# A change to a kernel

A Trainium2 kernel in Tile. Each change is traced through the code before it is run; then its result is given, and at the end why.

## The inputs

From the reference program:

~~~python
D_MODEL = 1024
BATCH = 1
SEQ = 1024
DEPTH = 1
RWKV_WIDTH = D_MODEL // 2
RWKV_HEAD = 64
RWKV_HEADS = RWKV_WIDTH // RWKV_HEAD
DECAY_RANK = 64
AAA_RANK = 64
GATE_RANK = 128
RWKV_SPLITS = (RWKV_WIDTH, 2 * RWKV_WIDTH, 3 * RWKV_WIDTH,
               3 * RWKV_WIDTH + DECAY_RANK, 3 * RWKV_WIDTH + DECAY_RANK + AAA_RANK)
N_RWKV_COLS = 3 * RWKV_WIDTH + DECAY_RANK + AAA_RANK + GATE_RANK
LNX_EPS = 64e-5
S5_WIDTH = D_MODEL // 2
S5_GROUP = 16
S5_GROUPS = S5_WIDTH // S5_GROUP
S5_STATE = 64
STEP_MIN = 1e-3
STEP_MAX = 1e-1
N_IN_COLS = N_RWKV_COLS + S5_WIDTH + 2 * D_MODEL
D_FF = 256 * ((8 * D_MODEL // 3 + 255) // 256)
CONV_WIDTH = 3
NORM_EPS = 1e-6
kernel_name = 'hybrid_rwkv7_s5_gated_merge_convffn'
~~~

The reference program's inputs, by name, type and shape:

~~~text
x: float32 [1, 1024, 1024]
norm_mix_pre: float32 [1, 1024]
norm_mix_post: float32 [1, 1024]
norm_ffn_pre: float32 [1, 1024]
norm_ffn_post: float32 [1, 1024]
w_in: float32 [1, 1024, 4352]
b_gate: float32 [1, 2048]
rwkv_shift_mu: float32 [1, 1792]
rwkv_w0: float32 [1, 512]
rwkv_w2: float32 [1, 64, 512]
rwkv_a0: float32 [1, 512]
rwkv_a2: float32 [1, 64, 512]
rwkv_g2: float32 [1, 128, 512]
rwkv_k_k: float32 [1, 512]
rwkv_k_a: float32 [1, 512]
rwkv_r_k: float32 [1, 8, 64]
rwkv_lnx_w: float32 [1, 512]
rwkv_lnx_b: float32 [1, 512]
s5_a_re: float32 [1, 32, 64]
s5_a_im: float32 [1, 32, 64]
s5_b_re: float32 [1, 32, 64, 16]
s5_b_im: float32 [1, 32, 64, 16]
s5_c_re: float32 [1, 32, 16, 64]
s5_c_im: float32 [1, 32, 16, 64]
s5_d: float32 [1, 512]
s5_log_step: float32 [1, 32]
s5_w_glu: float32 [1, 512, 512]
s5_b_glu: float32 [1, 512]
w_branch_rwkv: float32 [1, 512, 1024]
w_branch_s5: float32 [1, 512, 1024]
w_out: float32 [1, 1024, 1024]
ffn_w_up: float32 [1, 1024, 5632]
ffn_conv_w: float32 [1, 3, 5632]
ffn_conv_b: float32 [1, 5632]
ffn_w_down: float32 [1, 2816, 1024]
~~~

## The kernel

This version passes the check below. Parts that the changes do not touch are left out, as marked.

~~~python
import math
from contextlib import ExitStack
import numpy as np
import concourse.bass as bass
import concourse.tile as tile
from concourse import mybir
F32 = mybir.dt.float32
F32R = mybir.dt.float32r
I32 = mybir.dt.int32
AF = mybir.ActivationFunctionType
ALU = mybir.AluOpType
AX = mybir.AxisListType
PSUM = bass.MemoryType.PSUM
# ... lines 14 to 21 left out
HALF = (slice(0, 64), slice(64, 128))
# ... lines 23 to 59 left out
class Kern:
# ... lines 61 to 68 left out
    def nm(self, s):
        self.n += 1
        return f"{s}_{self.n}"
# ... lines 72 to 78 left out
        return self.ps.tile([128, 1024], F32, tag="mm", name=self.nm("mm"), bufs=2)
# ... lines 80 to 83 left out
        return self.ps.tile([128, 512], F32, tag="gm", name=self.nm("gm"), bufs=self.ngm)
    def rp(self, shape=(128, 512)):
        return self.ps.tile(list(shape), F32, tag="rp", name=self.nm("rp"), bufs=2)
    def chp(self, par=None):
        tag = "ch" if par is None else f"ch{par}"
        return self.ps.tile([128, 512], F32, tag=tag, name=self.nm("ch"), bufs=2)
    def cz(self):
        return [self.psx.tile([128, 512], F32, tag=f"cz{k}", name=self.nm("cz"), bufs=2) for k in range(2)]
# ... lines 92 to 96 left out
    def cst(self, name):
        o, n = CST[name]
        return self.csts[:, o:o + n]
    def rsqrt(self, x, n, tag):
        nc = self.nc
        V = nc.vector
# ... lines 103 to 129 left out
    def mm3_steps(self, ps, w, wk, xh, xl):
        wh, wl = w
        n = len(xh)
        for k in range(n):
# ... lines 134 to 137 left out
            mm = self.nc.tensor.matmul
# ... lines 139 to 145 left out
    def drive(self, lanes):
        lanes = [[prio, gen, 0.0] for prio, gen in lanes]
        while lanes:
            for lane in lanes:
                prio, gen, ready = lane
                if self.fill and not self.pause and self.credit < 0:
                    continue
                if ready() if callable(ready) else ready <= self.now:
                    with self.tc.high_priority(prio):
                        r = next(gen, None)
                    if r is None:
                        lanes.remove(lane)
                    else:
                        self.now += r[0]
                        self.credit -= PACE * r[0] * (r[2] if len(r) > 2 else 1)
                        lane[2] = r[1] if callable(r[1]) else self.now + r[1]
                    break
            else:
                if not self.background():
                    t = [x[2] for x in lanes if not callable(x[2])]
                    assert t, "no lane can run"
                    self.now = min(t)
# ... lines 168 to 180 left out
    def split(self, hi, lo, x, eng=None):
        self.nc.scalar.copy(hi, x)
        (eng or self.nc.vector).tensor_tensor(lo, x, hi.bitcast(F32), ALU.subtract)
    def split_half(self, hi, lo, x, eng=None):
        self.nc.scalar.mul(hi, x, 0.5)
        self.nc.vector.scalar_tensor_tensor(lo, x, 0.5, hi.bitcast(F32), ALU.mult, ALU.subtract)
    def hsplit(self, x, k, hp, half=False, eng=None):
        hi = hp.tile([128, 512], F32R, tag=f"hh{k}", name=self.nm("hh"), bufs=1)
        lo = hp.tile([128, 512], F32R, tag=f"hl{k}", name=self.nm("hl"), bufs=1)
# ... lines 190 to 195 left out
    def tm(self):
# ... lines 197 to 213 left out
    def setup(self):
# ... lines 215 to 222 left out
        self.last = self.const.tile([128, 14], F32, name="last")
# ... lines 224 to 240 left out
    def s5_setup(self):
        nc, V = self.nc, self.nc.vector
# ... lines 243 to 245 left out
        with self.tc.tile_pool(name="s5tmp", bufs=1) as pool:
# ... lines 247 to 308 left out
            rr = tt(rho, rlo, ALU.add)
# ... lines 310 to 352 left out
            def halves(top, bot, name):
                y = c.tile([128, 32], F32, name=name)
                for (x, sg), sl in ((top, slice(0, 64)), (bot, slice(64, 128))):
                    V.tensor_scalar(y[sl], x[sl], float(sg), None, ALU.mult)
# ... lines 357 to 371 left out
            for w in (1, 2, 4):
                br = ar[:, w:w + 1, :].to_broadcast([128, w, 32])
                bi = ai[:, w:w + 1, :].to_broadcast([128, w, 32])
# ... lines 375 to 395 left out
    def s5_load(self, b):
        g8 = slice(b * 8, b * 8 + 8)
        self.s5w[b] = []
        for n, j in (("s5_b", 0), ("s5_b", 1), ("s5_c", 0), ("s5_c", 1)):
            t = self.s5c.tile([128, 8, 16], F32, tag=f"{n}{j}", name=self.nm(n), bufs=2)
            self.nc.sync.dma_start(t, self.a[n][j, :, g8, :])
            self.s5w[b].append(t)
    def s5_tables(self, b, d):
        nc, V, G, A = self.nc, self.nc.vector, self.nc.gpsimd, self.nc.scalar
        s, a = self.s5, self.a
        g8 = slice(b * 8, b * 8 + 8)
        mm = nc.tensor.matmul
        def bc_c(x):
            return x[:, g8].unsqueeze(2).to_broadcast([128, 8, 16])
# ... lines 410 to 423 left out
        for t, x, p in ((w, bw, s["ar"]), (wt, bx, s["ai"])):
            V.tensor_tensor(t.rearrange("p g j c -> p j g c"), x.unsqueeze(1).to_broadcast([128, 8, 8, 16]),
                            p[:, 0:8, g8].unsqueeze(3).to_broadcast([128, 8, 8, 16]), ALU.mult)
# ... lines 427 to 430 left out
        def tab(eng, t, x, q, j0):
            eng.tensor_tensor(t[:, :, j0:9, :].rearrange("p g j c -> p j g c"), x.unsqueeze(1).to_broadcast([128, 9 - j0, 8, 16]),
                              q[:, j0:9, g8].unsqueeze(3).to_broadcast([128, 9 - j0, 8, 16]), ALU.mult)
# ... lines 434 to 442 left out
        ps = self.chk().rearrange("p (g n) -> p g n", n=128)
        for g in range(8):
            nc.tensor.transpose(ps[:, g], w[:, g], self.cst("ident"))
        A.copy(wT[:, :, 0:2, :], ps.rearrange("p g (a n) -> p g a n", n=64))
# ... lines 447 to 450 left out
        ps = self.chk().rearrange("p (g n) -> p g n", n=128)
        for g in range(8):
            mm(ps[0:16, g], bb[:, g, :], ca[:, g, 0:8, :], start=g % 4 == 0, stop=True, skip_group_check=True)
        A.copy(kpad[:, :, 7:15, :], ps[0:16].rearrange("p g (j c) -> p g j c", c=16))
        dg = self.s5p.tile([16, 8, 16], F32, tag="dg", name=self.nm("dg"))
        o, _ = CST["ident"]
        V.tensor_tensor(dg, self.csts[0:16, o:o + 16].unsqueeze(1).to_broadcast([16, 8, 16]),
                        s["d"][:, g8].unsqueeze(2).to_broadcast([16, 8, 16]), ALU.mult)
# ... lines 459 to 463 left out
        nrow = self.cst("nrow").unsqueeze(1).to_broadcast([128, 8, 128])
        def bc_n(x):
            return x[:, g8].unsqueeze(2).to_broadcast([128, 8, 128])
# ... lines 467 to 474 left out
        A.activation(sn, ph, AF.Sin, scale=SIN_SCALE)
        A.activation(cs, cs, AF.Sin, bias=self.hpi, scale=-SIN_SCALE)
        d.update(ca=ca, cb=cb, cs=cs, sn=sn, toep=toep, wT=wT)
        yield 1.8, T_TRIG
    def s5_batch(self, b, d, ys):
        nc, V, G, A = self.nc, self.nc.vector, self.nc.gpsimd, self.nc.scalar
        s = self.s5
        mm = nc.tensor.matmul
# ... lines 483 to 489 left out
        for p, o in ((p1, 0), (p2, 1)):
            for g in range(8):
                mm(p[:, g], wT[:, g, o:o + 2, :], u8[:, g, :], start=g % 4 == 0, stop=True, skip_group_check=True)
# ... lines 493 to 496 left out
        for g in range(8):
            gg = b * 8 + g
            V.tensor_tensor_scan(z[:, g, 1:128], s["rho"][:, gg:gg + 1].to_broadcast([128, 127]),
# ... lines 500 to 504 left out
        ps = self.chk().rearrange("p (g n) -> p g n", n=128)
        for g in range(8):
            mm(ps[:, g], toep[:, g], u8[:, g, :], start=g % 4 == 0, stop=False, skip_group_check=True)
            mm(ps[:, g], ca[:, g, 1:9, :], z[:, g, :], start=False, stop=False, skip_group_check=True)
            mm(ps[:, g], cb[:, g, 1:9, :], rot[:, g, :], start=False, stop=True, skip_group_check=True)
        A.copy(y8, ps)
        nc.sync.dma_start(ys.rearrange("j c g n -> (j c) g n"), y8)
        yield 5.4, 0
    def rwkv_setup(self):
        nc = self.nc
        self.S = self.rk.tile([128, 4, 64], F32, name="S")
        nc.gpsimd.memset(self.S, 0.0)
        self.rkb = self.rk.tile([128, 4, 128], F32, name="rkb")
        for p in range(4):
            nc.vector.tensor_scalar(self.rkb[:, p], self.cst("ones_bd"), self.vec("r_k", p), None, ALU.mult)
    def tg(self, tag, bufs, shape=(128, 512), dt=F32, pool=None):
        return (pool or self.rk).tile(list(shape), dt, tag=tag, name=self.nm(tag), bufs=bufs)
    def rwkv_tiles(self, d, g, th):
        pool = self.rk if g else self.rka
        d["ar"] = self.tg("ar", 1, (128, 2, 8, 128), pool=pool)
# ... lines 525 to 533 stand in the diff
        ident = self.cst("ident")
        def c64(x):
            return x.rearrange("p (c t) -> p c t", t=64)
        def ld(src):
            t = self.tg("ld", NLD)
            nc.sync.dma_start(t, src[:, o])
            return t
        L = []
        for u in range(2):
            p = 2 * g + u
            ar, bk = d["ar"][:, u], d["bk"][:, u]
            gf = d["gr"][:, u].rearrange("p c h t -> p (c h t)")
            e = dict(p=p, ar=ar, bk=bk, ar0=ar[:, :, 0:64], ar1=ar[:, :, 64:128], bk0=bk[:, :, 0:64], bk1=bk[:, :, 64:128],
# ... lines 547 to 556 stand in the diff
                mm(e["st"][:, tb], e["kk"][:, tb * 128:(tb + 1) * 128], self.cst("ones_bd")[:, 0:128:64], start=tb == 0,
                   stop=True, skip_group_check=True)
        for u, e in enumerate(L):
            p, tz = e["p"], e["tz"]
            y = self.small.tile([128, 8], F32, tag="sv", name=self.nm("sv"), bufs=2)
            V.tensor_scalar(y, e["st"].rearrange("p a b -> p (a b)"), 1e-24, None, ALU.max)
            V.reciprocal(y, y)
            V.tensor_tensor_scan(tz, self.cst("smask"), tz, 0.0, ALU.mult, ALU.add)
            G.memset(e["pe"][:, :, 0:1], 1.0)
            A.activation(e["pe"][:, :, 1:65], c64(tz), AF.Exp, scale=-0.5 * CDEC)
            A.activation(tz, tz, AF.Exp, scale=0.5 * CDEC)
            A.copy(c64(e["yb"]), y.unsqueeze(2).to_broadcast([128, 8, 64]))
            A.copy(pt[:, :, p], e["pe"][:, :, 64])
# ... lines 570 to 573 left out
        yield 0.6, T_KN, 1.5
        for e in L:
            e["kb"] = self.rp()
            for tb in range(4):
                nc.tensor.transpose(e["kb"][:, tb * 128:(tb + 1) * 128], e["yb"][:, tb * 128:(tb + 1) * 128], ident)
        for e in L:
# ... lines 580 to 585 left out
        yield 0.9, T_BK
        gm = self.cst("gmask").unsqueeze(1).to_broadcast([128, 4, 128])
        for u, e in enumerate(L):
            bk, ar = e["bk"], e["ar"]
            for q in range(2):
                ps = [x.rearrange("p (c t) -> p c t", t=128) for x in self.cz()]
                for c in range(4 * q, 4 * q + 4):
                    for k in range(2):
                        for h, sl in enumerate(HALF):
                            mm(ps[h][HALF[h ^ k], c % 4], bk[sl, c, 64 * k:64 * k + 64], ar[sl, c], start=c % 4 == 0,
                               stop=True, skip_group_check=True)
                for h in range(2):
                    V.tensor_tensor(d["gr"][:, u, 4 * q:4 * q + 4, h], ps[h], gm, ALU.mult)
            if u:
# ... lines 600 to 678 stand in the diff
                for c in range(8):
                    for h in range(2):
                        mm(p[u][hi[h], 0, c], d["gr"][lo[h], u, c, h, 32:64], xz[lo[h], u, c], start=c == 0, **kw)
        for p, xz in zip(P, Z):
            for u in range(2):
                for h in range(2):
                    A.copy(xz[hi[h], u], p[u][hi[h], 0])
        yield 1.6, T_LV
        for d, p, xz in zip(ds, P, Z):
            for u in range(2):
                for c in range(8):
                    for h in range(2):
                        mm(p[u][lo[h], 1, c], xz[hi[h], u, c], d["gr"][hi[h], u, c, h, 32:64], start=c == 0, **kw)
        for d, p in zip(ds, P):
            for u in range(2):
# ... lines 694 to 699 stand in the diff
        kw = dict(stop=True, skip_group_check=True)
        for g, d in enumerate(ds):
            V, gr, bkn = d["V"], d["gr"], d["bkn"]
            for u in range(2):
                j = 2 * g + u
                for h, own in enumerate(HALF):
                    sl = HALF[1 - h]
                    mm(z[0][own, 0, j], gr[sl, u, c, h, 0:64], V[sl, c, u], start=j == 0, **kw)
                    mm(z[1][sl, 0, j], gr[sl, u, c, h, 64:128], V[sl, c, u], start=j == 0, **kw)
# ... lines 709 to 715 stand in the diff
        self.yn = self.tg("mt", 1, (128, 2, 1024)).rearrange("p g (c u h i) -> p g c u h i", c=4, u=2, h=2)
        kw = dict(start=False, stop=True, skip_group_check=True)
        J = [(2 * g + u, u, d) for g, d in enumerate(ds) for u in range(2)]
        for c in range(8):
            z = self.z.pop(c)
            for j, u, d in J:
                for k in (1, 0):
                    for h, sl in enumerate(HALF):
                        mm(z[k][HALF[h ^ k], 0, j], d["ar"][sl, u, c, 64 * k:64 * k + 64], S[sl, j], **kw)
            p1 = self.small.tile([128, 4, 64], F32, tag="p1", name=self.nm("p1"), bufs=1)
            A.copy(p1, z[0][:, 0])
            yield 0.85, T_CH, 1.4
            for j, u, d in J:
                for h, sl in enumerate(HALF):
                    mm(z[1][sl, 1, j], d["gr"][sl, u, c, h, 0:64], p1[sl, j], **kw)
            U = self.small.tile([128, 4, 64], F32, tag="U", name=self.nm("U"), bufs=1)
            V.tensor_copy(U, z[1][:, 1])
            if c < 7:
                self.chain_v(ds, c + 1)
            yield 1.5, T_CH
            for j, u, d in J:
                for h, sl in enumerate(HALF):
                    mm(z[0][sl, 1, j], d["bkn"][sl, u, c, h], U[sl, j], **kw)
            for j, u, d in J:
                for h, sl in enumerate(HALF):
                    mm(z[1][HALF[1 - h], 0, j], d["gr"][sl, u, c, h, 64:128], U[sl, j], **kw)
            V.tensor_tensor(S, S, z[0][:, 1], ALU.add)
            V.tensor_tensor(S, S, pt[:, c].unsqueeze(2).to_broadcast([128, 4, 64]), ALU.mult)
# ... lines 744 to 750 stand in the diff
        for g in range(2):
            yn = self.yn[:, g].rearrange("p c u h i -> p (c u h) i")
            mean = self.small.tile([128, 16], F32, tag="lm", name=self.nm("lm"), bufs=2)
            V.tensor_reduce(mean, yn, AX.X, ALU.add)
            V.tensor_scalar(mean, mean, 1.0 / 64, None, ALU.mult)
            V.tensor_tensor(yn, yn, mean.unsqueeze(2).to_broadcast([128, 16, 64]), ALU.subtract)
            var = self.small.tile([128, 16], F32, tag="lv", name=self.nm("lv"), bufs=2)
            for j in range(2):
                sq = self.tg("ld", NLD, (128, 8, 64))
                A.activation(sq, yn[:, 8 * j:8 * j + 8], AF.Square)
# ... lines 761 to 763 left out
            V.tensor_tensor(yn, yn, y.unsqueeze(2).to_broadcast([128, 16, 64]), ALU.mult)
        yield 0, latency
        for g, d in enumerate(ds):
            ps = [self.rp((128, 4, 128)) for u in range(2)]
            for u in range(2):
                for c in range(4):
                    nc.tensor.transpose(ps[u][:, c], self.yn[:, g, c, u], self.cst("ident"))
            for u in range(2):
                p = 2 * g + u
                y1 = self.tg("ld", NLD)
                A.activation(y1, ps[u].rearrange("p c t -> p (c t)"), AF.Identity, bias=self.vec("lnx_b", p),
                             scale=self.vec("lnx_w", p))
                for src, op in ((d["bv"][u], ALU.add), (self.TG[p][:, o], ALU.mult)):
                    t = self.tg("ld", NLD)
# ... lines 778 to 781 left out
    def inproj(self, *jobs):
        ws = [self.load_w(self.a["w_in"][mt]) for mt, _ in jobs]
        for th in range(2):
            for w, (_, use) in zip(ws, jobs):
                ps = self.gmp()
                yield from self.mm3_steps(ps, w, 0, [h[0] for h in self.h[th]], [h[1] for h in self.h[th]])
                use(th, ps)
    def load_x(self, th, pool):
        xs = []
        for k in range(NK):
            x = pool.tile([128, 512], F32, name=self.nm("x"), tag="x", bufs=16)
            self.nc.sync.dma_start(x, self.a["x"][k * 128:k * 128 + 128, th * 512:th * 512 + 512])
            xs.append(x)
        return xs
    def norm(self, th, xs, pool):
# ... lines 797 to 811 left out
        nc.scalar.copy(rbc, bc)
        h = []
        for k in range(NK):
            nc.vector.scalar_tensor_tensor(xs[k], xs[k], self.vec("g_mix_pre", k), rbc, ALU.mult, ALU.mult)
            h.append(self.hsplit(xs[k], k, self.hp[th], eng=nc.gpsimd if k % 2 else nc.vector))
        self.h[th] = h
        yield 1.7, 5.0
    def shifted(self, ps, mt, th):
        V = self.nc.vector
        y = self.ev()
        mu = self.vec("mu", mt)
        self.nc.scalar.activation(y, ps, AF.Identity, scale=self.mu1[:, mt:mt + 1])
        V.scalar_tensor_tensor(y[:, 1:512], ps[:, 0:511], mu, y[:, 1:512], ALU.mult, ALU.add)
        if th == 0:
            V.tensor_copy(self.last[:, mt:mt + 1], ps[:, 511:512])
        else:
            V.scalar_tensor_tensor(y[:, 0:1], self.last[:, mt:mt + 1], mu, y[:, 0:1], ALU.mult, ALU.add)
        return y
    def shifted_into(self, xs, mt):
        nc = self.nc
        def use(th, ps):
            y = self.shifted(ps, mt, th)
            if mt == 12:
# ... lines 835 to 838 left out
            xs.append((self.lx(), self.lx()))
            self.split(*xs[-1], y)
        return use
    def lowrank(self, xs, js):
        nc = self.nc
        for j, hb, dst in js:
            w = self.load_w(self.a["w_lr"][j])
            for th in range(2):
                for p in range(4):
                    ps = self.gmp()
                    yield from self.mm3_steps(ps, w, p, [xs[th][0]], [xs[th][1]])
                    t = self.ev()
                    if hb is None:
                        nc.scalar.copy(t, ps)
# ... lines 853 to 857 left out
    def rkv(self, p):
        for mt in (4 + p, p, 8 + p):
            def use(th, ps):
                y = self.shifted(ps, mt, th)
                self.nc.sync.dma_start(self.RKV[mt][:, th * 512:th * 512 + 512], y)
            yield from self.inproj((mt, use))
    def mix_in(self):
        def mixed(a, b, n):
            for i, c in enumerate(a):
# ... lines 867 to 871 left out
            yield from b
        self.load_u8(self.stored)
        xs = [[], []]
        yield from self.inproj((12, self.shifted_into(xs[0], 12)))
        yield from mixed(self.rkv(0), self.lowrank(xs[0], ((0, "w0", self.TZ), (1, "a0", self.TA))), 3)
        yield from self.inproj((13, self.shifted_into(xs[1], 13)))
        yield from mixed(self.rkv(1), self.lowrank(xs[1], ((2, None, self.TG),)), 4)
        self.mixed_in = True
        for p in (2, 3):
            yield from self.rkv(p)
    def gate_tiles(self, *ms):
# ... lines 883 to 886 left out
        yield from self.inproj(*((18 + m, lambda th, ps, m=m: use(m, th, ps)) for m in ms))
# ... lines 888 to 890 left out
    def s5_in(self, pool):
        w = [self.load_w(self.a["w_in"][14 + b], pool=pool if b > 1 else None) for b in range(4)]
        for th in range(2):
# ... lines 894 to 899 left out
            for b in range(4):
                next(steps[b], None)
                y = self.ev((128, 8, 64))
                self.nc.scalar.copy(y.rearrange("p i n -> p n i"), ps[b].rearrange("p (n j) -> p n j", j=8)[:, :, ::-1])
# ... lines 904 to 918 left out
    def s5_split(self, hi, lo, y):
        r = [x.rearrange("p (n j) -> p n j", j=8) for x in (hi, lo)]
        self.nc.scalar.copy(r[0], y)
        self.nc.vector.tensor_tensor(r[1], y, r[0].bitcast(F32), ALU.subtract)
    def glu_tile(self, m, xs, t, y, to):
        nc = self.nc
        w = self.load_w(self.a["w_glu"][m])
        ps = self.gmp()
        yield from self.mm3_steps(ps, w, 0, [x[0] for x in xs], [x[1] for x in xs])
        t3 = t.rearrange("p (n j) -> p n j", j=8)
        nc.scalar.activation(t, ps, AF.Tanh, bias=self.hb["b_glu"][:, m:m + 1], scale=0.5)
        nc.vector.scalar_tensor_tensor(t3, t3, 1.0, y(), ALU.add, ALU.mult)
        self.split_half(*to, t)
    def gate(self, j, m, th, br, t, out):
# ... lines 933 to 935 left out
        ps = self.gmp()
        yield from self.mm3_steps(ps, w, 0, [b[0] for b in br], [b[1] for b in br])
        nc.vector.scalar_tensor_tensor(out, t, 1.0, ps, ALU.add, ALU.mult)
    def merge_load(self):
        if self.outs >= 2 and not self.yr:
            for k in range(4):
                self.yr.append(self.tg("ld", NLD))
# ... lines 943 to 946 left out
    def merge(self, mg):
# ... lines 948 to 961 left out
        first = []
        for i in range(NK + MGAP):
            if i < NK:
                first.append(self.hp[1].tile([128, 512], F32, tag=f"h{'lh'[i // 4]}{i % 4}", name=self.nm("hl"), bufs=1))
# ... lines 966 to 988 left out
    def merge_s5(self, first):
        s8 = (128, 8, 64)
        slots, xs = self.slots, self.xs5
        br = []
        for m in range(4):
            br.append(slots("eb", m))
            yield from self.glu_tile(m, xs, self.et(), lambda: self.s5_y(self.et(s8), m, 1), br[m])
        for m in range(NK):
            if m == 0 and not self.chained:
                self.pause = True
            self.mark = True
            yield 0
            self.mark = False
            first.append(self.early.tile([128, 512], F32, tag=f"ex{m}", name=self.nm("e"), bufs=1))
            yield from self.gate(1, m, 1, br, self.et(), first[m])
# ... lines 1004 to 1018 left out
    def post_norm(self, src, ss, th, gain, resid, store, squares=None):
# ... lines 1020 to 1083 left out
    def prep_t(self, j):
        V = self.nc.vector
# ... lines 1086 to 1090 left out
        for n in range(4):
# ... lines 1092 to 1095 left out
            hi, lo = [self.topp.tile([128, 512], F32R, tag=f"{c}{n}{j}", name=self.nm("t"), bufs=1) for c in "hl"]
# ... lines 1097 to 1102 left out
        nc.scalar.activation(y, ps, AF.Identity, bias=self.vec("cb", i), scale=self.vec("cw2", i))
# ... lines 1104 to 1113 left out
        ps = self.gmp()
        yield from self.mm3_steps(ps, w, 0, [h[0] for h in self.h[th]], [h[1] for h in self.h[th]])
# ... lines 1116 to 1127 left out
    def fast_weights(self, i, a1):
        nc, V, hp = self.nc, self.nc.vector, self.hp[1]
        L, R = slice(0, 512), slice(512, 1024)
# ... lines 1131 to 1150 left out
    def product(self, ps, w, xs, first):
        (wh, wl), o = w
        mm = self.nc.tensor.matmul
# ... lines 1154 to 1158 left out
    def fast_up(self, begun):
        V, A = self.nc.vector, self.nc.scalar
# ... lines 1161 to 1181 left out
        def first(i, d):
# ... lines 1183 to 1202 left out
        for i in range(i0, FT):
# ... lines 1204 to 1213 left out
            last = d
# ... lines 1215 to 1220 left out
    def down(self, dq0, dqf, dqt, dqa, dqs, dqb):
        nc, V, A = self.nc, self.nc.vector, self.nc.scalar
        mm = nc.tensor.matmul
# ... lines 1224 to 1299 left out
        def product(prep, ps, first, evict, between=lambda g: None):
            for g in range(ng):
# ... lines 1302 to 1306 left out
                for q, m in qm:
                    step(op, q, m, ps[m], first and g == 0 and q == 0, g == ng - 1 and q == n - 1)
# ... lines 1309 to 1319 left out
        def resid(th):
            xs = []
            for m in range(0, NK, 2):
                t = cache("T" if th == 0 else "A", (0, 1, 3, 4)[m // 2])
                for q in range(2):
                    x = t[:, q * 512:q * 512 + 512]
                    nc.sync.dma_start(x, self.X1[(m + q) * 128:(m + q) * 128 + 128, th * 512:th * 512 + 512])
                    xs.append(x)
# ... lines 1328 to 1337 left out
        def keep1(m):
            f[0][m] = ft(f"p{m}")
            A.copy(f[0][m], b[m])
# ... lines 1341 to 1343 left out
        def keep2(m):
            f[1][m] = ft(f"q{m}")
            A.copy(f[1][m], b[m])
        def c22(m):
            y = f[1][4 + m] = ft(f"r{m}")
            A.copy(y, b[m])
            add(y, y, x[m])
        def c21(m):
            y = f[0][4 + m] = ft(f"s{m}")
            A.copy(y, b[m])
            squares(0, y)
            squares(1, f[1][4 + m])
        def c12(m):
# ... lines 1357 to 1359 left out
            else:
                last.append(acc[1])
                acc[1] = None
                squares(1, f[1][m])
        def middle(g):
# ... lines 1365 to 1369 left out
            elif g == 1:
# ... lines 1371 to 1373 left out
                A.copy(d["bc"], bc)
# ... lines 1375 to 1377 left out
        d, last = {}, []
# ... lines 1379 to 1386 left out
        self.sumsq(ss, last[0], True)
# ... lines 1388 to 1392 left out
    def build(self):
        tc, nc = self.tc, self.nc
        with tc.tile_pool(name="const", bufs=1) as self.const, tc.tile_pool(name="small", bufs=1) as self.small, \
                tc.tile_pool(name="dram", bufs=1, space=DRAM) as self.dram:
            def dr(n, shape=(128, T)):
                return self.dram.tile(list(shape), F32, name=n)
# ... lines 1399 to 1410 left out
            with tc.manual_schedule(engines={mybir.EngineType.PE}), \
                    tc.tile_pool(name="pad", bufs=1, side="right") as pad:
                self.nc.gpsimd.memset(pad.tile([128, 8], F32, name="pad"), 0.0)
                with tc.tile_pool(name="hp0", bufs=1, side="right") as hp0, \
                        tc.tile_pool(name="hp1", bufs=1, side="right") as hp1, ExitStack() as tops:
                    self.hp = (hp0, hp1)
                    with ExitStack() as low:
# ... lines 1418 to 1423 left out
                        with tc.tile_pool(name="work2", bufs=NT2B) as self.work:
                            self.mix_out(mx)
                        self.early_stack.close()
                        self.topp = tops.enter_context(tc.tile_pool(name="topp", bufs=1, side="right"))
# ... lines 1428 to 1430 left out
                        self.fill, self.fill_prio = [self.first_units(0)], 0
                        self.drive([(HP2, self.mid_norms(1, mx))])
                        self.drain()
                        for j, _ in enumerate(self.parts(self.first_units(1), 4)):
# ... lines 1435 to 1439 left out
                    with tc.tile_pool(name="upz", bufs=1) as upz, tc.tile_pool(name="ups", bufs=1) as ups, \
                            tc.tile_pool(name="upr", bufs=1) as upr, tc.tile_pool(name="upy", bufs=1) as upy:
# ... lines 1442 to 1444 left out
                with ExitStack() as st:
                    def pool(n, **k):
                        return st.enter_context(tc.tile_pool(name=n, bufs=1, **k))
# ... lines 1448 to 1451 left out
    def parts(self, gen, n):
        for i, _ in enumerate(gen):
            if i % (16 * NFIRST // n) == 0:
                yield
    def mix_out(self, mx):
        mg = []
        merge = self.merge_rk(self.first, mg)
        with self.tc.high_priority(HPW):
            next(merge)
        self.fill += [merge, self.outproj(1, mg, mx)]
        self.drive([(HP2, self.mid_norms(0, self.mx0))])
        self.drain()
    def front_half(self):
# ... lines 1465 to 1468 left out
        self.mark, self.chained = False, False
        self.s5_in_done, self.stored, self.mixed_in, self.open = -1, None, False, 0
        with tc.tile_pool(name="lxp", bufs=4) as self.lxp, tc.tile_pool(name="s5c", bufs=1) as self.s5c, \
                tc.tile_pool(name="u8p", bufs=1) as u8p, tc.tile_pool(name="eva", bufs=NEVA) as self.evp, \
                tc.tile_pool(name="psx", bufs=1, space=PSUM) as self.psx:
            self.ps, self.ngm = self.psx, 4
            self.u8 = [u8p.tile([128, 8, 128], F32, name=f"u8_{b}") for b in range(4)]
            with tc.tile_pool(name="xp", bufs=1) as xp:
                with tc.high_priority(HPN):
# ... lines 1478 to 1484 left out
                    xs.append(self.load_x(1, xp))
                self.fill = [self.s5_in(xp), self.mix_in()] + [self.gate_tiles(m) for m in range(14)] + [
                    self.merge_loads(), self.gate_tiles(14, 15)]
                self.outs, self.yr = 0, []
                self.drive([(HPN, self.norm(1, xs[1], xp))])
                self.drain(lambda: self.stored == 3)
                with tc.high_priority(HP):
                    self.s5_setup()
            with tc.tile_pool(name="s5p", bufs=1) as self.s5p:
                self.s5d = [{} for _ in range(4)]
                self.tabs = self.s5_done = -1
                self.drive([(HP, self.s5_lane()), (HP, self.tab_lane())])
                self.drain(lambda: self.mixed_in and not self.open)
        self.early_stack = ExitStack()
        self.rka = self.early_stack.enter_context(tc.tile_pool(name="rka", bufs=1, side="right"))
        with tc.tile_pool(name="rk", bufs=1) as self.rk, tc.tile_pool(name="evb", bufs=NEV) as self.evp, \
                tc.tile_pool(name="psy", bufs=1, space=PSUM) as self.psx:
# ... lines 1502 to 1511 stand in the diff
            yield 0, lambda: self.s5_in_done >= b and self.tabs >= b
            yield from self.s5_batch(b, self.s5d[b], self.YU[b])
            self.s5_done = b
    def tab_lane(self):
        for b in range(4):
            yield 0, lambda: self.s5_done >= b - 2
            yield from self.s5_tables(b, self.s5d[b])
# ... lines 1519 to 1553 stand in the diff
            yield 0, lambda: self.chains > th
            out = self.rwkv_out(self.ds[th], th, T_LE if th else T_LN)
# ... lines 1556 to 1574 stand in the diff
NWL = 4
NWF = 2
NEV = 3
NFIRST = 4
DGROUPS = ((0, 1), (2, 3), (10,), (4, 5), (6, 7), (8, 9))
OUTORD = ((0, 1, 2, 3, 4, 5, 6, 7), (4, 5, 6, 7, 0, 1, 2, 3))
NT2C = 7
NSET = 3
NSB = 2
NT4 = 8
# ... lines 1585 to 1589 left out
HP, HP2 = 100000, 200000
# ... lines 1591 to 1593 left out
_INS = ("x", "w_in", "vec", "cst", "w_lr", "w_glu", "w_br", "w_out", "w_up", "w_down",
        "s5_a", "s5_ls", "s5_b", "s5_c", "s5_d")
def _layout(i):
# ... lines 1597 to 1617 left out
    return {
        "x": np.ascontiguousarray(f["x"].T), "w_in": tiles(f["w_in"]), "vec": np.ascontiguousarray(vec),
        "cst": _constants(), "w_lr": lr, "w_glu": tiles(f["s5_w_glu"]),
# ... lines 1621 to 1628 left out
def kernel(**inputs):
    import concourse.bacc as _bacc
    from concourse.bass_utils import run_bass_kernel_spmd as _run
# ... lines 1632 to 1643 left out
~~~

## The check

Each version is built for the chip and then run in the instruction-level simulator with its race detector on. The run must end, and the outputs must be finite and agree with the reference within bounds. A version can fail by a data race, a semaphore race, a deadlock, NaN or inf, wrong values, a read of memory that it has not written, or a refusal by the build. The simulator fills memory that was never written with NaN and refuses most reads of bytes that still belong to an earlier tile. Tile gives a tile its slot at its first write; tiles of one tag take their slots in the order in which the code first writes them, while other ready work may be reordered; a deadlock over slots is found when the kernel is built.

## Change 1, to the kernel above

~~~diff
--- before.py
+++ after.py
@@ -525,9 +525,9 @@
         d["bk"] = self.tg(f"bk{g}", 1, (128, 2, 8, 128), pool=self.rka)
         d["gr"] = self.tg("gr", 1, (128, 2, 8, 2, 128), pool=pool)
         d["V"] = self.tg(f"V{g}", 1, (128, 8, 2, 64))
-        d["md"] = self.dram.tile([2, 2, 16, 32, 32], F32, tag="md", name=self.nm("md"), bufs=3)
+        d["md"] = self.md[th][g]
         d["bv"] = self.dram.tile([2, 128, 512], F32, tag="bv", name=self.nm("bv"), bufs=3)
-    def rwkv_front(self, d, g, th, pt):
+    def rwkv_front(self, d, g, th, pt, start):
         nc, V, G, A = self.nc, self.nc.vector, self.nc.gpsimd, self.nc.scalar
         mm = nc.tensor.matmul
         o = slice(th * 512, th * 512 + 512)
@@ -547,10 +547,13 @@
                      kk=gf[:, 0:512], yb=gf[:, 512:1024], pe=gf[:, 1024:1544].rearrange("p (c t) -> p c t", t=65))
             L.append(e)
             e["k"], e["ta"], e["tz"] = (ld(x) for x in (self.RKV[4 + p], self.TA[p], self.TZ[p]))
+        yield 0, start
+        for e in L:
+            p = e["p"]
             G.tensor_scalar(e["bk1"], c64(e["ta"]), self.ka_h[:, p:p + 1], self.ka_1[:, p:p + 1], ALU.mult, ALU.add)
             G.tensor_tensor(e["bk1"], e["bk1"], c64(e["k"]), ALU.mult)
             A.activation(e["kk"], e["k"], AF.Square, scale=self.vec("k_k", p))
-        yield 0, T_LD
+        yield 0, T_SQ
         for e in L:
             e["st"] = self.rp((128, 4, 2))
             for tb in range(4):
@@ -600,79 +603,81 @@
                 for f in L:
                     f["pb"] = self.rp()
                     mm(f["pb"], self.rkb[:, f["p"]], f["r"], start=True, stop=True)
-            for blk in range(2):
-                for h in range(2):
-                    q = 64 * h + 32 * blk
-                    nc.gpsimd.dma_start(d["md"][u, blk].rearrange("(c h) q t -> h q c t", h=2)[h],
-                                        d["gr"][q:q + 32, u, :, h, 32 * blk:32 * blk + 32])
-            yield (2.2, T_GR) if u == 0 else (4.0, T_NT)
+            if u:
+                for blk in range(2):
+                    for h in range(2):
+                        q = 64 * h + 32 * blk
+                        nc.gpsimd.dma_start(d["md"][blk].rearrange("(e h) q t -> h q e t", h=2)[h],
+                                            d["gr"][q:q + 32, :, :, h, 32 * blk:32 * blk + 32].rearrange("p u c t -> p (u c) t"))
+            else:
+                self.masked += 1
+            yield (2.2, T_GR) if u == 0 else (3.0, T_NF)
         for u, e in enumerate(L):
             V.tensor_tensor(e["r"], e["pb"], e["v"], ALU.mult)
             nc.gpsimd.dma_start(d["bv"][u], e["r"])
         d["v"] = [e["v"] for e in L]
-    def rwkv_nat(self, d):
+    def rwkv_nat(self, d, last):
         A = self.nc.scalar
         mm = self.nc.tensor.matmul
         ident = self.cst("ident")
         nat = [[x.rearrange("p (c t) -> p c t", t=64) for x in self.cz()] for u in range(2)]
-        pv = [self.rp((128, 8, 64)) for u in range(2)]
+        pv = [self.rp((128, 8, 64)) for u in range(1 if last else 2)]
         for u in range(2):
             for c in range(8):
                 for k in range(2):
                     for h, sl in enumerate(HALF):
                         mm(nat[u][h][HALF[h ^ k], c], d["bk"][sl, u, c, 64 * k:64 * k + 64], ident[sl, sl], start=c == 0,
                            stop=True, skip_group_check=True)
-            for c in range(8):
-                for h, sl in enumerate(HALF):
-                    mm(pv[u][HALF[1 - h], c], d["v"][u][sl, 64 * c:64 * c + 64], ident[sl, sl], start=c == 0, stop=True,
-                       skip_group_check=True)
+            if u == 0 or not last:
+                self.nat_v(d, u, pv[u])
         d["bkn"] = d["bk"].rearrange("p u c (h i) -> p u c h i", h=2)
         for u in range(2):
             for h in range(2):
                 A.copy(d["bkn"][:, u, :, h], nat[u][h])
-            A.copy(d["V"][:, :, u], pv[u])
-        return pv[1]
-    def rwkv_inv(self, d):
-        nc, V, A = self.nc, self.nc.vector, self.nc.scalar
-        mt = self.tg("mt", 1, (128, 2, 1024))
-        x = self.tg("x", 1, (128, 2, 8, 32), pool=self.rka)
-        for rr in range(4):
-            nc.gpsimd.dma_start(mt[32 * rr:32 * rr + 32], d["md"].rearrange("u b c q t -> (b c) u (q t)"))
-        mt = mt.rearrange("p u (q t) -> p u q t", t=32)
-        xi = self.cst("xinit").rearrange("p (s t) -> p s t", t=32)
-        for u in range(2):
-            V.tensor_tensor(x[:, u], xi[:, :, 0:1].to_broadcast([128, 8, 32]), mt[:, u, 0:1].to_broadcast([128, 8, 32]), ALU.mult)
-        V.tensor_tensor(x, x, xi.unsqueeze(1).to_broadcast([128, 2, 8, 32]), ALU.add)
+    def nat_v(self, d, u, ps):
+        for c in range(8):
+            for h, sl in enumerate(HALF):
+                self.nc.tensor.matmul(ps[HALF[1 - h], c], d["v"][u][sl, 64 * c:64 * c + 64], self.cst("ident")[sl, sl],
+                                      start=c == 0, stop=True, skip_group_check=True)
+        self.nc.scalar.copy(d["V"][:, :, u], ps)
+    def rwkv_inv(self, ds, th):
+        nc, V = self.nc, self.nc.vector
+        mt = self.tg("mt", 1, (128, 2048))[:, 0:1024]
+        x = self.tg("x", 1, (128, 1024), pool=self.rka)
+        nc.gpsimd.memset(x, 0.0)
+        nc.gpsimd.memset(x[:, 0:1024:33], 1.0)
+        nc.gpsimd.dma_start(mt, self.md[th].rearrange("g b e q t -> (g b e) (q t)"))
+        mt, x2 = (t.rearrange("p (q t) -> p q t", t=32) for t in (mt, x))
+        V.tensor_copy(x2[:, 0, 1:32], mt[:, 0, 1:32])
         for q in range(1, 31):
-            ns, m = q // 4 + 1, 31 - q
+            n, m = q + 1, 31 - q
             tm = self.tg("tm", 1, (128, 256), pool=self.rka)
-            tv = tm[:, :2 * ns * m].rearrange("p (u s t) -> p u s t", t=m, u=2)
-            V.tensor_tensor(tv, x[:, :, 0:ns, q:q + 1].to_broadcast([128, 2, ns, m]),
-                            mt[:, :, q:q + 1, q + 1:32].to_broadcast([128, 2, ns, m]), ALU.mult)
-            V.tensor_tensor(x[:, :, 0:ns, q + 1:32], x[:, :, 0:ns, q + 1:32], tv, ALU.add)
-        xds = self.dram.tile([32, 2, 8, 4, 32], F32, tag="xd", name=self.nm("xd"), bufs=2)
-        for rr in range(4):
-            nc.gpsimd.dma_start(xds.rearrange("p u s r t -> p (u s) r t")[:, :, rr],
-                                x[32 * rr:32 * rr + 32].rearrange("p u s t -> p (u s) t"))
-        for u in range(2):
+            tv = tm[:, :n * m].rearrange("p (s t) -> p s t", t=m)
+            V.tensor_tensor(tv, x2[:, 0:n, q:q + 1].to_broadcast([128, n, m]),
+                            mt[:, q:q + 1, q + 1:32].to_broadcast([128, n, m]), ALU.mult)
+            V.tensor_tensor(x2[:, 0:n, q + 1:32], x2[:, 0:n, q + 1:32], tv, ALU.add)
+        xds = self.dram.tile([2, 2, 32, 32, 32], F32, tag="xd", name=self.nm("xd"), bufs=2)
+        nc.gpsimd.dma_start(xds.rearrange("g b e s t -> (g b e) (s t)"), x)
+        for g, d in enumerate(ds):
             for blk in range(2):
-                xd = xds[16 * blk:16 * blk + 16, u].rearrange("(c h) s r t -> h (s r) c t", h=2)
                 for h in range(2):
                     o = 64 * h + 32 * blk
-                    nc.gpsimd.dma_start(d["gr"][o:o + 32, u, :, h, 32 * blk:32 * blk + 32], xd[h])
-    def rwkv_level(self, ds, tie):
+                    nc.gpsimd.dma_start(d["gr"][o:o + 32, :, :, h, 32 * blk:32 * blk + 32].rearrange("p u c t -> p (u c) t"),
+                                        xds[g, blk].rearrange("(e h) s t -> h s e t", h=2)[h])
+    def rwkv_level(self, ds):
         A, V = self.nc.scalar, self.nc.vector
         mm = self.nc.tensor.matmul
-        P = [[x.rearrange("p (k c t) -> p k c t", k=2, t=32) for x in y] for y in (self.cz(), (self.rp(), self.rp()))]
+        P = [[x.rearrange("p (k c t) -> p k c t", k=2, t=32) for x in y] for y in (self.cz(), self.cz())]
         lo, hi = (slice(0, 32), slice(64, 96)), (slice(32, 64), slice(96, 128))
+        tie = self.rp((128, 8, 64))
+        self.nat_v(ds[1], 1, tie)
         Z = [self.tg("ld", NLD).rearrange("p (u c t) -> p u c t", u=2, t=32) for _ in ds]
         for d, xz in zip(ds, Z):
             A.copy(xz[:, :, 0, 0:1], tie[:, 0:2, 0:1])
-            for u in range(2):
-                for h in range(2):
-                    V.transpose(xz[lo[h], u], d["gr"][lo[h], u, :, h, 0:32])
-        self.chain_v(ds, 0)
-        yield 1.0, T_LT
+            for h in range(2):
+                V.transpose(xz[lo[h]].rearrange("p u c t -> p (u c) t"),
+                            d["gr"][lo[h], :, :, h, 0:32].rearrange("p u c t -> p (u c) t"))
+        yield 0.4, T_LT
         kw = dict(stop=True, skip_group_check=True)
         for d, p, xz in zip(ds, P, Z):
             for u in range(2):
@@ -694,6 +699,8 @@
                 for h in range(2):
                     A.copy(d["gr"][lo[h], u, :, h, 32:64], p[u][lo[h], 1])
         yield 1.6, T_LV
+        self.chain_v(ds, 0)
+        yield 0.6, 0
     def chain_v(self, ds, c):
         mm = self.nc.tensor.matmul
         z = self.z[c] = [x.rearrange("p (n j i) -> p n j i", j=4, i=64) for x in self.cz()]
@@ -709,7 +716,7 @@
                 for h, own in enumerate(HALF):
                     sl = HALF[1 - h]
                     mm(z[0][own, 1, j], bkn[sl, u, c, h], V[sl, c, u], start=False, **kw)
-    def rwkv_chain(self, ds, pt):
+    def rwkv_chain(self, ds, pt, th):
         nc, V, A = self.nc, self.nc.vector, self.nc.scalar
         mm = nc.tensor.matmul
         S = self.S
@@ -744,7 +751,8 @@
             o = 64 * (c % 2)
             for h in range(2):
                 A.copy(self.yn[o:o + 64, :, c // 2, :, h], z[1][HALF[1 - h], 0].rearrange("p (g u) i -> p g u i", u=2))
-            yield 0.85, T_CS, 1.4
+            self.chunks += 2 if th == 0 else 0
+            yield 0.85, T_CH, 1.4
     def rwkv_out(self, ds, th, latency):
         nc, V, G, A = self.nc, self.nc.vector, self.nc.gpsimd, self.nc.scalar
         o = slice(th * 512, th * 512 + 512)
@@ -1502,10 +1510,11 @@
             self.ps, self.ngm = self.psx, 2
             self.rwkv_setup()
             self.ds = [[{}, {}], [{}, {}]]
-            self.fronts, self.preps, self.chains, self.outs, self.z = 0, 0, 0, 0, {}
+            self.fronts, self.masked, self.preps, self.chains, self.chunks, self.outs, self.z = 0, 0, 0, 0, 0, 0, {}
+            self.md = [self.dram.tile([2, 2, 32, 32, 32], F32, name=f"md{th}") for th in range(2)]
             self.pts = [self.tg("pt", 2, (128, 8, 4)) for th in range(2)]
             mg, self.mx0 = [], []
-            self.drive([(HP, self.prep_lane()), (HP2, self.chain_lane()), (HP2, self.out_lane(mg))])
+            self.drive([(HP, self.prep_lane(0)), (HP, self.prep_lane(1)), (HP2, self.chain_lane()), (HP2, self.out_lane(mg))])
             self.drain(lambda: self.mark)
     def s5_lane(self):
         for b in range(4):
@@ -1519,35 +1528,33 @@
             if b < 2:
                 self.s5_load(b + 2)
             self.tabs = b
-    def prep_lane(self):
+    def prep_lane(self, g):
         for th in range(2):
-            yield 0, lambda: self.chains >= th
-            for g in range(2):
-                d = self.ds[th][g]
-                self.rwkv_tiles(d, g, th)
-                yield from self.rwkv_front(d, g, th, self.pts[th])
+            yield 0, (lambda: self.masked >= 2 * th + 1) if g else (lambda: self.chunks >= 14 * th)
+            d = self.ds[th][g]
+            self.rwkv_tiles(d, g, th)
+            yield from self.rwkv_front(d, g, th, self.pts[th], (lambda: self.chains >= 1) if th > g else T_LD)
+            self.fronts += 1
+            if g:
                 with self.tc.high_priority(HPW):
-                    self.rwkv_inv(d)
-                self.fronts += 1
-                if g:
-                    yield 0, T_INV
-                    self.preps += 1
+                    self.rwkv_inv(self.ds[th], th)
+                yield 0, T_INV
+                self.preps += 1
     def chain_lane(self):
         for th in range(2):
             ds = self.ds[th]
-            yield 0, lambda: self.fronts >= 2 * th + 1
-            self.rwkv_nat(ds[0])
-            yield 2.0, lambda: self.preps > th
-            tie = self.rwkv_nat(ds[1])
-            yield 2.0, T_NT
-            yield from self.rwkv_level(ds, tie)
+            for g in range(2):
+                yield 0, lambda: self.fronts >= 2 * th + 1 + g
+                self.rwkv_nat(ds[g], g)
+                yield 2.0, T_NT
+            yield 0, lambda: self.preps > th
+            yield from self.rwkv_level(ds)
             yield 0, lambda: self.outs >= 2 * th
-            yield from self.rwkv_chain(ds, self.pts[th])
+            yield from self.rwkv_chain(ds, self.pts[th], th)
             if th:
                 self.early_stack.close()
                 self.early = self.early_stack.enter_context(self.tc.tile_pool(name="early", bufs=1, side="right"))
-                self.first, self.chained = [], True
-                self.fill.append(self.merge_s5(self.first))
+                self.chained = True
             self.chains += 1
     def out_lane(self, mg):
         for th in range(2):
@@ -1556,19 +1563,21 @@
             yield next(out)
             if th:
                 self.s5_inputs()
+                self.first = []
+                self.fill.append(self.merge_s5(self.first))
             yield from out
             self.outs += 2
             if th == 0:
                 self.fill += [self.merge(mg), self.outproj(0, mg, self.mx0)]
 T_US, T_TAB0, T_TAB, T_TRIG, T_SCAN = 5.0, 20.0, 20.0, 12.0, 13.0
-T_LD, T_LT = 9.0, 4.0
+T_LD, T_SQ, T_LT = 6.0, 3.0, 3.5
 NEVA = 4
-T_KN, T_BK, T_GR, T_INV, T_LV, T_CH, T_CS = 7.0, 7.0, 3.5, 41.0, 1.0, 0.8, 1.4
-T_NT, T_LN, T_LE = 1.5, 18.0, 11.0
+T_KN, T_BK, T_GR, T_NF, T_INV, T_LV, T_CH = 6.0, 7.0, 3.5, 5.0, 52.0, 1.0, 0.8
+T_NT, T_LN, T_LE = 2.5, 26.0, 20.0
 T_X = 8.0
 T_N0, T_RS, T_N1, T_N2, T_N4, T_N5, T_N3 = 2.5, 4.0, 2.2, 5.0, 1.6, 40.0, 2.0
 NET = 5
-MGAP = 1
+MGAP = 2
 PACE, CREDIT = 0.8, 2.0
 NLD = 10
 NWH = 4
~~~

### Trace

1. Hunks in order.
- `rwkv_tiles`: `d["md"]` becomes `self.md[th][g]`, shape [2,32,32,32]; `rwkv_front` gains `start`.
- Front: the three loads per u (tag `ld`) precede `yield 0, start`; GpSimd and ScalarE work follows it.
- Front tail, nat, inv, level: the `md` store runs once at u=1 over (u c); `masked` counts at u=0; `nat_v` is split out, and (g=1, u=1) is deferred to `rwkv_level`; one inversion covers both groups, `mt` is [128,2048] sliced to 1024, `x` is [128,1024], `tm` stays [128,256]; `P` takes `cz()` twice; `tie` is a new `rp` tile.
- `chain_v(ds, 0)` moves to the end of level.
- `rwkv_chain` gains `th` and counts `chunks`.
- Setup: `md` tiles per th, two prep lanes.
- Lanes: new gates; `merge_s5` moves to `out_lane`; timing constants, `MGAP`.

2. Layout of `md`. The write `d["md"][blk].rearrange("(e h) q t -> h q e t", h=2)[h]` is [32 q, 16 e, 32 t]. The source is [32 p, 16 (u c), 32 t]. In `gr` (128,2,8,2,128) the c step is 256 and the u step 2048 = 8·256, so (u c) merges. The read `(g b e) (q t)` gives 2·2·32 = 128 partitions of 1024. Partition = 64g + 32blk + 2(8u+c) + h. Both fronts write all blk and h before `rwkv_inv`, provided g=0's front has ended; step 6 tests that.

3. Does `tv` fit `tm`? `tv = tm[:, :n * m]` with n = q+1, m = 31−q. q=1: 2·30 = 60. q=14: 15·17 = 255. q=15: 16·16 = 256. q=16: 17·15 = 255. q=30: 31·1 = 31. The maximum is exactly 256, the width of `tm`.

4. Inversion values. Old start: X = I + I[:,0]·M[0,:], so row 0 = e0 + M[0,:], including M[0,0]. New start: memset 0, `x[:, 0:1024:33]` = 1 at 0, 33, …, 1023 (32 diagonal entries), then `x2[:, 0, 1:32] = mt[:, 0, 1:32]`. The two differ only by M[0,0]. Both loops read only `mt[q, q+1:32]`, which treats M as strictly upper; the values of `gmask` are left out. At step q, column q of X is nonzero only in rows 0..q, which is `0:n`. The old rows s·4+rr with s < q//4+1 covered the same set. `x` is wholly written by the first memset before any read. The second memset touches the same partitions as the first, and Tile tracks the write-after-write.

5. Write back. `xds` as `(g b e) (s t)` mirrors the partition order of step 2. `xds[g, blk].rearrange("(e h) s t -> h s e t")[h]` is [32 s,16,32], landing on `gr[o:o+32, (u c), h, 32blk:32blk+32]`. The old order was row (s r), c, t: same orientation. Descriptors: 32·16 = 512 runs of 128 B per DMA, twice the old 256. None transposes, so the GpSimd queue is legal.

6. Does g=0's front end before `rwkv_inv`? Lane 1 starts at `masked >= 2*th+1`. th=0: lane 0 sets masked = 1 at its u=0 masking, lane 1 sets 2; th=1 needs 3, set by lane 0's second front. Lane 0 then waits T_GR = 3.5, runs u=1 with the `md` store, waits T_NF = 5 and finishes. Lane 1 must still pass T_LD 6, T_SQ 3, T_KN 6, T_BK 7, T_GR 3.5 and T_NF 5, over 30 units. Lane 0 is listed first at equal readiness. So `fronts` = 1 means g=0, and `md[th][0]` is traced before its read. At th=1 lane 1 starts even later relative to lane 0's compute, since lane 0 first waits on `chains >= 1`.

7. Early start of lane 0 at th=1. `chunks` rises by 2 per chunk at th=0; 14 is reached after c=6. Lane 0 then creates tiles and issues six `ld` loads, then waits on `start` = `chains >= 1` (th > g holds for th=1, g=0). Slots come at first write. `ar`, `bk0`, `gr` of th=1 are first written after `start`, when chain 0's last reads at c=7 are already traced. The chain allocates no `ld` tile, so the held loads do not block c=7.

8. Tag `ld`, 10 slots, th=0. Front 0: k, ta, tz ×2 = 6, then r and v in left-out lines (`e["r"]`, `e["v"]`), 4 more. When lane 1 loads its 6, k, ta, tz of g=0 have had their last reads in the bk stage, as far as printed; r, v of g=0 hold 4: total 10. Those 4 free at the front's tail and in `rwkv_nat(ds[0], 0)`, gated by `fronts >= 1`, about 8.5 units later. Lane 1's r, v loads come at least 9 units after its start, and they issue on the sync queue, which nat does not need. In level: `v[1]` of g=1 is held, plus two `Z`: well under 10.

9. Tag `ld` at th=1, with `rwkv_out(th=0)` running. Six held by lane 0; out takes `sq` ×2 per g (short-lived), later one `y1` and two `t` per u. `merge_load` takes 4 only once `outs >= 2`. The order relative to lane 1's six depends on T_LN = 26 and on left-out lines; no cycle can be formed from printed lines, and none can be excluded in full.

10. PSUM. Tags in `psy`: `cz0`, `cz1`, `rp`, `gm` at 2 slots each, 8 banks, no new tag. Level: P[0], P[1] take both slots of each `cz`; their writes follow the nat copies of g=1. `chain_v(ds, 0)` is now traced after the final `A.copy(d["gr"][lo[h], ...], p[u][lo[h], 1])`, so its slot frees without a later instruction. Nat g=0 interleaving with lane 1's masking: each generator step allocates, fills and evacuates its `cz` tiles within itself. `rp`: `st`, `pb` cross yields in pairs. Lane 0's `pb` pair lives from u=1 masking for T_NF = 5; lane 1's `st` is traced after start + 6 + 3 = 9, lane 0's tail at about 3.5 + 3 + 5 plus costs. Lane 1 starts at now after the 2.2 cost: lane 0's u=1 at +3.5, cost 3.0 gives +6.5, tail at +11.5. Lane 1's square step is ready at +6, runs at about +6.5, `st` ready at +9.5. So `st` matmuls are traced before the tail that frees `pb`.

11. Is that a cycle? The tail readers are `V.tensor_tensor(e["r"], e["pb"], e["v"], ...)` on VectorE. They need only the `pb` matmuls, earlier on PE, and `v`. VectorE work on `st` is traced earlier but is not ready, and only PE is under `manual_schedule`; other ready work may be reordered. The multiply runs, `pb` frees, `st` proceeds. The `rp` first-write order stays pb, pb, st, st. No cycle.

12. Moved reads. `tie` is written on all 128 partitions and c 0..7 by `nat_v` before `tie[:, 0:2, 0:1]` is read. `d["V"][:, :, 1]` of g=1 is written there, before `chain_v`. `V.transpose` runs on 32 partitions, [32,16,32], in SBUF, input and output starting at the same partition; `xz` steps 256 and 32 merge. `chain_v` reads `gr[sl, ..., h, 0:64]` with sl the other half, which inv and level do not alter. `self.yn` keeps tag `mt` at 8 KiB; th=1's `mt` waits for out(0)'s transposes, which depend on nothing later. `self.first` is set in `out_lane` after `s5_inputs()`, before `mix_out`. SBUF does not grow.

13. Weighing. Shapes, indices and first reads close. What stays open is slot pressure on `ld` and `rp` under overlapped lanes, found at build if cyclic; no cycle follows from the printed lines. The riskiest new access is `tm[:, :n * m]`, closed by `(128, 256)` at q=15; the riskiest ordering is `st` against `pb`, closed by step 11. The forecast is a pass, with a slot deadlock as the main alternative.

Verdict before the run: it passes the check (chance of passing: 66 in 100).

### Result

The version failed with a data race.

~~~text
PsumBankConflict: PSUM bank conflict (core 0): PE WRITE(cz_759_4127) and the earlier PE WRITE(cz_759_4127) both use PSUM bank 6, partitions 64-95, and nothing orders them: the earlier instruction is PE instruction #2019 and engine PE is only synchronized with PE instructions through #1961. PSUM collision: two Tensor Engine matmuls from different row tiles (stationary operands at SBUF partitions 64 and 0, tiling mode 64x64) write the same PSUM bank quadrant (partitions 64-127 and 64-127) without ordering. The PE array runs different row tiles of one tiling mode concurrently; on trn2 this is NRT error 1004 (PSUM_COLLISION) at 4 or more fp32 columns per matmul and silently wrong sums at 1-2 columns.
Prior Instruction I-4147 :  PE Matmult out=[dt.float32@cz_759_4127_set+32960:[[512, 64], [1, 64]]] in=[dt.float32@V1_593_2877_set+65600:[[1024, 64], [1, 64]], dt.float32@gr_592_2876_set+264256:[[4096, 64], [1, 64]]] start_tensor_calc=False stop_tensor_calc=True tile_size=(64, 64) tile_position=(64, 64) 
Current Instruction I-4153 :  PE Matmult out=[dt.float32@cz_759_4127_set+32768:[[512, 64], [1, 64]]] in=[dt.float32@S_2584_set:[[256, 64], [1, 64]], dt.float32@ar_543_2595_set+64:[[2048, 64], [1, 64]]] start_tensor_calc=False stop_tensor_calc=True tile_size=(64, 64) tile_position=(0, 64) 
~~~

## Trying a fix

Both writes hit partitions 64-127 of `cz_759_4127`, `z[1]` of chunk 0. The earlier (I-4147) is `chain_v`'s `mm(z[1][sl, 0, j], ...)` with u=1, j=3, row tile 64. The current (I-4153) is `rwkv_chain`'s first matmul, k=1, h=0, reading `S` and `ar` at partition 0. The change moved `self.chain_v(ds, 0)` behind the level products; formerly their copies put a round trip through another engine between the two. Later chunks get one through U and S. `z[0]` has the same slip: `chain_v` writes half h from rows 1-h, the chain from rows h. A repair must make the first S matmuls wait for all of `chain_v`. Moving the call back would need a third slot of `cz0` and `cz1`, as `P` holds both. S, read by every first matmul, can carry the dependency.

~~~diff
--- before.py
+++ after.py
@@ -701,4 +701,5 @@
         yield 1.6, T_LV
         self.chain_v(ds, 0)
+        V.scalar_tensor_tensor(self.S[:, :, 0:1], self.z[0][0][:, 1, :, 0:1], 0.0, self.S[:, :, 0:1], ALU.mult, ALU.add)
         yield 0.6, 0
     def chain_v(self, ds, c):
~~~

VectorE reads column 0 of `z[0][:, 1]` for all four j, so it waits for `chain_v`'s last matmul, j=3, h=1, and thus for the writes before it. Every first S matmul then waits for that VectorE write, for `z[1]` and `z[0]`, in both th. The product with 0.0 adds zero to finite S, and all read elements are written. No tile or slot is added. The main risk is a hidden later fault in the overlapped lanes or in left-out lines. Chance of passing: 80 in 100.

The patched version passed the check.

The pass bears out that the missing order was the fault. The message names one pair of matmuls; the same code, and now the same wait, stands at the start of both halves. It says nothing of a chip, where the patched version was not run. The patch cures: PE waits for a VectorE read of `chain_v`'s last output. It makes the chain's first matmuls at c=0 wait for one more VectorE instruction, and a non-finite value in column 0 of `z[0][:, 1]` would reach `S` before chunk 0's matmuls instead of only at the sum into `S` that ends the chunk. "Moving the call back would need a third slot" holds only while `P[1]` stays in `cz`; with `P[1]` in `rp`, as before the change, the call before the level products is another place to mend.

## Why change 1 failed

The Trainium skill, "PSUM — Partial Sum Buffer", states that software must order different row tiles writing one bank, and that two such writes colliding in one bank and quadrant raise error 1004 at four or more columns; these matmuls write 64. Before the change the level stages stood between the pair. For c ≥ 1, `V.tensor_tensor(S, S, z[0][:, 1], ALU.add)` protects it: it follows matmuls issued after `chain_v`, and the next chunk reads `S`.

The trace in hindsight. Step 10 visited the move and tested only slots: "`chain_v(ds, 0)` is now traced after the final `A.copy(...)`, so its slot frees without a later instruction." Step 12 tested only what it reads. No step listed its new neighbour on PE or the waits that no longer stood between it and the chain; PE program order was taken as enough. The printed lines were sufficient to find this.

Other errors: step 12's "SBUF does not grow" is false, since `x` goes from 2·8·32 = 512 to 1024 fp32, 2 KiB more per partition. Step 4's "the same set" was a superset: rows up to 4·(q//4)+3. Step 8's "8.5 units" omits the 3.0 cost that step 10 counts to reach 11.5. Step 6's "even later" at th=1 is false: lane 1 opens at `self.masked >= 2 * th + 1`, which lane 0 sets at its u=0 masking in both halves, so the offset is the same. Step 10 lists `st` among the tiles that cross yields, but its printed write and read both stand before `yield 0.6, T_KN, 1.5`. Step 13 called `st` against `pb` the riskiest ordering; the one that failed was `chain_v(ds, 0)` against the chain's first matmul. The slot deadlock that step 13 named as the main alternative did not appear, and the patched version passed with those lanes as the change left them.

To carry over. When a block of matmuls is moved, compare its writes with those of the matmuls that now come before and after it on PE. If two from different row tiles of one tiling mode write the same PSUM bank and quadrant, name the wait or explicit drain that orders them, and check the first loop trip separately, where the carried dependency is absent.
